# A change to a kernel

A Trainium2 kernel in Tile. Each change is traced through the code before it is run; then its result is given, and at the end why.

## The inputs

From the reference program:

~~~python
D_MODEL = 1024
BATCH = 1
SEQ = 256
DEPTH = 2
ATTN_HEADS = 8
ATTN_HEAD_DIM = 64
ATTN_WIDTH = ATTN_HEADS * ATTN_HEAD_DIM
MOBA_BLOCK = 256
MOBA_TOPK = 3
Q_CHUNK = 16
SGU_GROUPS = 8
SGU_WIDTH = 512
SGU_GROUP_DIM = SGU_WIDTH // SGU_GROUPS
SGU_CHUNK = 128
SSM_WIDTH = 512
SSM_GROUP_DIM = 16
SSM_GROUPS = SSM_WIDTH // SSM_GROUP_DIM
SSM_STATE = 64
N_BRANCHES = 3
OFF_K = ATTN_WIDTH
OFF_V = 2 * ATTN_WIDTH
OFF_SGU = 3 * ATTN_WIDTH
OFF_SSM = OFF_SGU + 2 * SGU_WIDTH
OFF_GATE = OFF_SSM + SSM_WIDTH
IN_COLS = OFF_GATE + N_BRANCHES * D_MODEL
D_FF_DENSE = 2816
N_EXPERTS = 8
TOP_K = 2
D_FF_EXPERT = 3584
N_DENSE = (DEPTH + 1) // 2
N_MOE = DEPTH // 2
DN_ALPHA = (2.0 * DEPTH) ** 0.25
DN_BETA = (8.0 * DEPTH) ** -0.25
LN_EPS = 1e-5
kernel_name = 'hybrid_moba_sgu_s5_moe_deepnorm'
~~~

The reference program's inputs, by name, type and shape:

~~~text
x: float32 [1, 256, 1024]
w_in: float32 [2, 1024, 6144]
gate_bias: float32 [2, 3, 1024]
sgu_ws: float32 [2, 8, 128, 128]
sgu_bias: float32 [2, 8, 128]
sgu_ln_g: float32 [2, 8, 64]
sgu_ln_b: float32 [2, 8, 64]
ssm_lam_re: float32 [2, 32, 64]
ssm_lam_im: float32 [2, 32, 64]
ssm_log_dt: float32 [2, 32]
ssm_b_re: float32 [2, 32, 64, 16]
ssm_b_im: float32 [2, 32, 64, 16]
ssm_c_re: float32 [2, 32, 16, 64]
ssm_c_im: float32 [2, 32, 16, 64]
ssm_d: float32 [2, 512]
ssm_w_glu: float32 [2, 512, 512]
ssm_b_glu: float32 [2, 512]
p_attn: float32 [2, 512, 1024]
p_sgu: float32 [2, 512, 1024]
p_ssm: float32 [2, 512, 1024]
w_out: float32 [2, 1024, 1024]
ln1_g: float32 [2, 1024]
ln1_b: float32 [2, 1024]
ffn_w_gate: float32 [1, 1024, 2816]
ffn_w_up: float32 [1, 1024, 2816]
ffn_w_down: float32 [1, 2816, 1024]
moe_router: float32 [1, 1024, 8]
moe_router_bias: float32 [1, 8]
moe_w_gate: float32 [1, 8, 1024, 3584]
moe_w_up: float32 [1, 8, 1024, 3584]
moe_w_down: float32 [1, 8, 3584, 1024]
ln2_g: float32 [2, 1024]
ln2_b: float32 [2, 1024]
~~~

## The kernel

This version passes the check below. Parts that the changes do not touch are left out, as marked.

~~~python
import contextlib
import itertools
import math
import numpy as np
import concourse.bass as bass
import concourse.tile as tile
from concourse import mybir
# ... lines 8 to 13 stand in the diff
PSUM = bass.MemoryType.PSUM
L = 2
D = 1024
T = 256
NE = 8
ALPHA = (2.0 * L) ** 0.25
# ... lines 20 to 29 left out
def host_layouts(i):
    f = {k: np.asarray(v) for k, v in i.items()}
    ca = np.ascontiguousarray
    o = {}
    x = f["x"][0]
    o["xT"] = ca(x.T.reshape(8, 128, 256).transpose(1, 0, 2).reshape(128, 2048))
    o["xt"] = ca(x.reshape(2, 128, 1024))
    w = f["w_in"].reshape(L, 8, 128, 12, 512)
    def st(w, n):
        w = w.reshape(L, 8, 128, n, 2, 2, 128)
        return ca(w.transpose(0, 3, 4, 2, 5, 1, 6).reshape(L, n, 2, 128, 2048))
    def mv(w, n):
        w = w.reshape(L, 2, 4, 128, n, 512)
        return ca(w.transpose(0, 4, 1, 3, 2, 5).reshape(L, n, 2, 128, 2048))
    o["w_st"] = st(w[:, :, :, [0, 1, 3, 5, 6, 7, 8, 9, 10, 11]].reshape(L, 8, 128, 5120), 10)
    o["w_mv"] = mv(w[:, :, :, [2, 4]], 2)
    p = np.stack([f["p_attn"], f["p_sgu"], f["p_ssm"]], 1)
    p = p.reshape(L, 3, 4, 128, 2, 2, 256)
    o["p"] = ca(p.transpose(0, 1, 4, 3, 5, 2, 6).reshape(L, 3, 2, 128, 2048))
    o["w_out"] = mv(f["w_out"].reshape(L, 8, 128, 2, 512), 2)
    g = f["ssm_w_glu"].reshape(L, 4, 128, 2, 256)
    o["w_glu"] = ca(g.transpose(0, 2, 3, 1, 4).reshape(L, 128, 2048))
    def hp(a):
        a = a.reshape((L, 16, 2) + a.shape[2:])
        a = a.transpose((2, 3, 0, 1) + tuple(range(4, a.ndim)))
        return a.reshape((128,) + a.shape[2:])
    c = np.zeros((128, C_N), np.float32)
    c[:, C_LRE:C_LRE + 32] = hp(f["ssm_lam_re"]).reshape(128, 32)
    c[:, C_LIM:C_LIM + 32] = hp(f["ssm_lam_im"]).reshape(128, 32)
    c[:, C_LDT:C_LDT + 32] = hp(np.broadcast_to(f["ssm_log_dt"][:, :, None], (L, 32, 64))).reshape(128, 32)
    d = f["ssm_d"].reshape(L, 16, 32).transpose(2, 0, 1).reshape(1, 32, 32)
    c[:, C_D:C_D + 32] = np.broadcast_to(d, (4, 32, 32)).reshape(128, 32)
    c[:, C_GB:C_GB + 48] = f["gate_bias"].reshape(L, 24, 128).transpose(2, 0, 1).reshape(128, 48)
    c[:, C_BG:C_BG + 8] = f["ssm_b_glu"].reshape(L, 4, 128).transpose(2, 0, 1).reshape(128, 8)
    g = f["sgu_ln_g"].reshape(L, 4, 128)
    c[:, C_SG:C_SG + 8] = g.transpose(2, 0, 1).reshape(128, 8)
# ... lines 66 to 68 left out
    o["s5"] = ca(s.reshape(4, 128, L, 4, 64).transpose(2, 3, 1, 0, 4).reshape(L, 4, 128, 256))
    o["wsT"] = ca(f["sgu_ws"].transpose(0, 3, 1, 2).reshape(L, 128, 1024))
    bs = f["sgu_bias"].reshape(L, 4, 2, 1, 128)
    o["bsT"] = ca(np.broadcast_to(bs, (L, 4, 2, 64, 128)).transpose(0, 2, 3, 1, 4).reshape(L, 128, 512))
    o["sgb"] = ca(f["sgu_ln_b"].reshape(L, 512))
    o["ln"] = ca(np.stack([f["ln1_g"], f["ln1_b"], f["ln2_g"], f["ln2_b"]], 1))
    g = np.stack([f["ffn_w_gate"][0], f["ffn_w_up"][0]], 0)
    for n, j in (("ffn_g0", 0), ("ffn_u0", 1)):
        o[n] = ca(g[j, :, 0:512].reshape(2, 4, 128, 512).transpose(0, 2, 1, 3).reshape(2, 128, 2048))
    g = g[:, :, 512:].reshape(2, 8, 128, 18, 128)
# ... lines 79 to 85 stand in the diff
    w = f["moe_w_down"][0].reshape(8, 7, 2, 2, 128, 1024)
    o["moe_d"] = ca(w.transpose(0, 1, 2, 4, 3, 5).reshape(8, 7, 2, 128, 2048))
    return o
# ... lines 89 to 95 stand in the diff
    def add(self, lane, name, gen):
        self.lanes.setdefault(lane, []).append((name, gen))
        self.hold.setdefault(lane, 0.0)
    def _step(self, lane):
        q = self.lanes[lane]
# ... lines 101 to 103 left out
        except StopIteration:
            self.done.add(name)
# ... lines 106 to 111 left out
    def advance(self, budget, us):
# ... lines 113 to 115 left out
        while spent < budget:
            live = [k for k, q in self.lanes.items() if q and self.hold[k] <= 0]
            if not live:
                break
# ... lines 120 to 122 left out
    def finish(self, name):
        lane = next((k for k, q in self.lanes.items() if any(n == name for n, _ in q)), None)
        n = 0
        while lane is not None and name not in self.done:
# ... lines 127 to 131 left out
class K:
    LOOK = 3
    def __init__(self, nc, tc, a, ctx, taps=None, stop=None):
        self.nc, self.tc, self.a, self.taps, self.stop = nc, tc, a, taps or {}, stop
        e = ctx.enter_context
        self.cp = e(tc.tile_pool(name="cp", bufs=1))
        self.wp = e(tc.tile_pool(name="wp", bufs=WB))
# ... lines 139 to 144 stand in the diff
        if name in self.taps:
            if ap.dtype != F32:
                ap = ap.bitcast(F32)
            self.nc.sync.dma_start(self.a[name], ap)
    def g4(self, name, dt=F32):
        return self.gp.tile([128, 1024], dt, tag="g4", name=name)
    def big(self, name):
        return self.wx.tile([128, 2048], F32, tag="wx", name=name)
    def mm(self, name):
        return self.mp.tile([128, 512], F32, tag="mm", name=name)
    def ax(self, name):
        return self.axp.tile([128, 512], F32, tag="ax", name=name)
    def hl(self, h, l, src, scale=None):
        if scale is None:
            self.nc.scalar.activation(h, src, AF.Copy)
            self.nc.vector.tensor_tensor(l, src, h.bitcast(F32), op=OP.subtract)
        else:
            self.nc.scalar.activation(h, src, AF.Copy, scale=scale)
            self.nc.vector.scalar_tensor_tensor(l, src, scale, h.bitcast(F32), op0=OP.mult, op1=OP.subtract)
    def halves(self, src, nm):
        box = []
        def quarter(j):
            def get():
                if not box:
                    kind = next(self.seq) if self.seq else "w"
                    if kind == "g":
                        box.extend(self.g4(nm) for _ in range(2))
# ... lines 172 to 177 left out
                return box[j]
            return get
        return quarter(0), quarter(1)
    def split(self, u):
# ... lines 182 to 198 stand in the diff
                self.side.finish(name)
            for f in u.before:
                f()
            u.mm(*(u.of or u).hl)
            if late is not None:
                late()
            late = u.after
            credit -= u.cost
            credit -= self.side.advance(credit, u.us)
        if late is not None:
            late()
    def prod_st(self, o, wh, wl, nk, ncol, c0, xh, xl, t=slice(0, 256)):
        mm = self.nc.tensor.matmul
        for k in range(nk):
            s = slice(k * ncol + c0, k * ncol + c0 + 128)
            x = slice(k * 256 + t.start, k * 256 + t.stop)
# ... lines 215 to 217 left out
    def prod_mv(self, o, xh, xl, xs, wh, wl, ws, first, last):
        mm = self.nc.tensor.matmul
        n = len(xs)
        for k in range(n):
            mm(o, xh[:, xs[k]], wh[:, ws[k]], start=first and k == 0, stop=False)
            mm(o, xh[:, xs[k]], wl[:, ws[k]], start=False, stop=False)
            mm(o, xl[:, xs[k]], wh[:, ws[k]], start=False, stop=last and k == n - 1)
    def st_units(self, src, nm, after):
        out = []
        for h in range(2):
            qs = self.halves(src[h], nm)
            box = []
            for j in range(2):
                def mm(wh, wl, j=j, box=box):
                    if j == 0:
                        box.append(self.mm(nm))
                    self.prod_st(box[0][:, 256 * j:256 * j + 256], wh, wl, 8, 128, 0, self.XTH, self.XTL)
# ... lines 235 to 238 left out
    def mv_units(self, blocks, xh, xl, by_quarter=False):
        first, second = [], []
        for src, nm, after in blocks:
            qs = [q for h in range(2) for q in self.halves(src[h], nm)]
            ps = {}
            for c, out in ((0, first), (1, second)):
                for q in range(4):
                    def mm(wh, wl, c=c, q=q, nm=nm, ps=ps):
                        if q == 0:
                            ps[c] = self.mm(nm)
                        xs = []
                        for k in (2 * q, 2 * q + 1):
                            x_h, c0 = xh(k)
                            x_l, _ = xl(k)
                            xs.append(slice(c0 + 128 * c, c0 + 128 * c + 128))
                        ws = [slice(0, 512), slice(512, 1024)]
                        self.prod_mv(ps[c], x_h, x_l, xs, wh, wl, ws, q == 0, q == 3)
                    def aft(c=c, ps=ps, after=after):
                        after(ps[c], c)
                    of = first[len(second)] if c else None
                    out.append(Unit(qs[q], mm, aft if q == 3 else None, us=1.29, of=of))
# ... lines 260 to 262 left out
    def consts(self):
        nc, cp, a = self.nc, self.cp, self.a
        G = nc.gpsimd
        cst = cp.tile([128, C_N], F32, name="cst")
        G.dma_start(cst, a["cst"])
        self.cst = cst
        ones = cp.tile([128, 128], F32, name="ones")
        G.memset(ones, 1.0)
        self.ones = ones
        ident = cp.tile([128, 128], F32, name="ident")
        G.affine_select(out=ident, in_=ones, pattern=[[-1, 128]], compare_op=OP.is_equal,
                        fill=0.0, base=0, channel_multiplier=1)
        self.ident = ident
        mask = cp.tile([128, 384], F32, name="mask")
        G.memset(mask, 0.0)
        for o in (0, 256):
            G.affine_select(out=mask[:, o:o + 128], in_=mask[:, o:o + 128], pattern=[[-1, 128]],
                            compare_op=OP.is_ge, fill=-1e30, base=0, channel_multiplier=1)
# ... lines 281 to 291 left out
    def s5_tiny(self):
        nc, cp = self.nc, self.cp
        V = nc.vector
        n = [0, 0]
        tn = self.g4("tn")
        def t(k=None):
# ... lines 298 to 300 left out
            if k:
                return cp.tile([128, 32], F32, name=k)
# ... lines 303 to 411 left out
    def s5(self, l):
        nc = self.nc
        V = nc.vector
# ... lines 415 to 430 left out
        for g in range(2):
            py = self.ax("py2")
            p4 = py.rearrange("p (l b c) -> p l b c", l=2, b=4)
            for j in range(2):
                lo = 2 * g + j
# ... lines 436 to 446 left out
    def s5_tables(self, l):
        G = self.nc.gpsimd
        q = slice(16 * l, 16 * l + 16)
        ct, st = self.g4("ct"), self.g4("st")
        tmp = self.g4("ttmp")
# ... lines 452 to 455 left out
        for k in range(6):
            er = self.E[k][0][:, q, None].to_broadcast([128, 16, n])
            ei = self.E[k][1][:, q, None].to_broadcast([128, 16, n])
            t1 = tmp[:, 0:16 * n].rearrange("p (q c) -> p q c", c=n)
            t2 = tmp[:, 512:512 + 16 * n].rearrange("p (q c) -> p q c", c=n)
            lo, hi = slice(0, n), slice(n, 2 * n)
# ... lines 462 to 508 left out
    def s5_block(self, l, b, bc):
        nc = self.nc
        V = nc.vector
# ... lines 512 to 514 left out
        t1, t2 = (pr_[:, 256 * i:256 * i + 256].rearrange("p (q m i) -> p q m i", q=4, m=4) for i in range(2))
# ... lines 516 to 568 left out
        for lo in range(3):
# ... lines 570 to 574 left out
    def s5_scan(self, l, b, ct, st):
        nc = self.nc
        V = nc.vector
# ... lines 578 to 580 left out
        pp = self.ax("pp")
# ... lines 582 to 589 left out
        t1, t2, dec = (tq[:, 256 * i:256 * i + 256] for i in range(3))
# ... lines 591 to 596 left out
        V.tensor_tensor(t1, pr, cs, op=OP.mult)
        V.tensor_tensor(t2, pi, sn, op=OP.mult)
        V.tensor_tensor(vr, t1, t2, op=OP.add)
        yield 1.2
        V.tensor_tensor(t1, pi, cs, op=OP.mult)
        V.tensor_tensor(t2, pr, sn, op=OP.mult)
        V.tensor_tensor(vi, t1, t2, op=OP.subtract)
        yield 1.0
        V.tensor_tensor_scan(xr, dec, vr, 0.0, op0=OP.mult, op1=OP.add)
        V.tensor_tensor_scan(xi, dec, vi, 0.0, op0=OP.mult, op1=OP.add)
        yield 0.8
        V.tensor_tensor(t1, xr, cs, op=OP.mult)
        V.tensor_tensor(t2, xi, sn, op=OP.mult)
        V.tensor_tensor(vr, t1, t2, op=OP.subtract)
        yield 1.0
        V.tensor_tensor(t1, xr, sn, op=OP.mult)
        V.tensor_tensor(t2, xi, cs, op=OP.mult)
        V.tensor_tensor(vi, t1, t2, op=OP.add)
        yield 1.0
        yield -3.5
        py = self.ax("py")
# ... lines 618 to 627 left out
    def sgu(self, l):
        nc = self.nc
        V, G = nc.vector, nc.gpsimd
# ... lines 631 to 633 left out
        G.affine_select(out=w3, in_=w3, pattern=[[0, 8], [1, 128]], compare_op=OP.is_ge, fill=0.0,
                        base=0, channel_multiplier=-1)
# ... lines 636 to 640 left out
        V.tensor_tensor(bs, bs, pb, op=OP.add)
        yield 0.6
        z4 = zv.rearrange("p (a d) -> p a d", d=64)
        st = self.sp.tile([128, 4, 16], F32, tag="sst", name="sst")
# ... lines 645 to 683 left out
    def sgu_loads(self, l):
        G = self.nc.gpsimd
        self.wsT = self.g4("wsT")
        G.dma_start(self.wsT, self.a["wsT"][l])
        sgb = self.g4("sgb")
        self.sgb, self.bs = sgb[:, 0:512], sgb[:, 512:1024]
        G.dma_start(self.sgb, self.a["sgb"][l:l + 1].to_broadcast([128, 512]))
        G.dma_start(self.bs, self.a["bsT"][l])
    def attention(self, l):
        nc = self.nc
        V = nc.vector
        qT, kT, v = self.q, self.k, self.v
        yh, yl = self.g4("yah", F32R), self.g4("yal", F32R)
        st = self.sp.tile([128, 4, 16], F32, tag="ast", name="ast")
        cols = ((0, 128), (128, 384))
        for hp in range(4):
            pss = []
            for e in range(2):
                r = slice(64 * e, 64 * e + 64)
                ps = self.ax("ps")
# ... lines 704 to 708 left out
            s = self.sp.tile([128, 2, 384], F32, tag="s", name="s", bufs=1)
            for e in range(2):
                for c, (a, b) in enumerate(cols):
                    i = 4 * hp + 2 * e + c
                    V.tensor_tensor_reduce(out=s[:, e, a:b], in0=pss[e][:, a:b], in1=self.mask[:, a:b], scale=1.0,
                                           scalar=-3e38, op0=OP.add, op1=OP.max, accum_out=st[:, 0, i:i + 1])
            h4 = slice(4 * hp, 4 * hp + 4)
            V.tensor_scalar(st[:, 1, h4], st[:, 0, h4], -0.125, None, op0=OP.mult)
            yield 1.2
            for e in range(2):
                for c, (a, b) in enumerate(cols):
                    i = 4 * hp + 2 * e + c
                    nc.scalar.activation(s[:, e, a:b], s[:, e, a:b], AF.Exp, bias=st[:, 1, i:i + 1],
                                         scale=0.125, accum_out=st[:, 2, i:i + 1])
            yield 0.1
            V.reciprocal(st[:, 3, h4], st[:, 2, h4])
            for e in range(2):
                for c, (a, b) in enumerate(cols):
                    i = 4 * hp + 2 * e + c
                    nc.scalar.activation(s[:, e, a:b], s[:, e, a:b], AF.Copy, scale=st[:, 3, i:i + 1])
            yield 0.1
            yield -5.0
            sT = self.sp.tile([128, 2, 384], F32, tag="sT", name="sT", bufs=1)
            pts = []
            for e in range(2):
                pt = self.ax("ptr")
                for j in range(3):
                    nc.tensor.transpose(pt[:, 128 * j:128 * j + 128], s[:, e, 128 * j:128 * j + 128], self.ident)
# ... lines 737 to 740 left out
            py = self.ax("pya")
            for e in range(2):
                h = 2 * hp + e
                r = slice(64 * e, 64 * e + 64)
# ... lines 745 to 747 left out
            s = slice(256 * hp, 256 * hp + 256)
            if self.taps:
                yt = self.sp.tile([128, 256], F32, tag="yt", name="yt", bufs=1)
                V.tensor_copy(yt, py[:, 0:256])
                self.tap(f"d_ya{l}_{hp}", yt)
            self.hl(yh[:, s], yl[:, s], py[:, 0:256])
            yield 0.4
        self.ya = (yh, yl)
    def ln_params(self, l, n):
        g, b = self.g4("lng"), self.g4("lnb")
# ... lines 758 to 776 stand in the diff
        tl = self.XTL.rearrange("p (k t) -> p k t", k=8)
        for g in range(2):
            pt = self.ax("xtp")
            for j in range(4):
                k = 4 * g + j
                nc.tensor.transpose(pt[:, 128 * j:128 * j + 128], self.X[c][:, 128 * k:128 * k + 128], self.ident)
            p3 = pt.rearrange("p (k t) -> p k t", k=4)
            o = (slice(None), slice(4 * g, 4 * g + 4), slice(128 * c, 128 * c + 128))
            self.hl(th[o], tl[o], p3)
    def z_load(self, c):
        z = self.g4(f"z{c}")
        self.nc.gpsimd.dma_start(z, self.xd[c])
        return z
# ... lines 790 to 798 stand in the diff
        self.tap(f"d_{'xf'[n]}{l}_{c}", x)
    def mixer(self, l):
        nc, a = self.nc, self.a
        V = nc.vector
        side = self.side
        units = []
# ... lines 805 to 813 left out
        def u_after(ps, h):
# ... lines 815 to 818 left out
            if h == 1:
                self.have.add(f"u{l}")
        units += self.mv_units([(a["w_mv"][l, 1], "zv", to("zv", AF.Gelu_apprx_tanh)),
                                (a["w_mv"][l, 0], "v", to("v", AF.Copy))], xt(self.XTH), xt(self.XTL), l == 0)
        if l:
            units[5].before.append(lambda: self.x_transpose(1))
        units += self.st_units(a["w_st"][l, 3], "u", u_after)
        units += self.st_units(a["w_st"][l, 0], "q", to("q", AF.Copy))
        units += self.st_units(a["w_st"][l, 1], "k",
                               to("k", AF.Copy, lambda: side.add("B", f"attn{l}", self.attention(l))))
        units += self.st_units(a["w_st"][l, 2], "zu",
                               to("zu", AF.Gelu_apprx_tanh, lambda: side.add("C", f"sgu{l}", self.sgu(l))))
# ... lines 831 to 844 left out
        def project(b, get, first, name):
            out = []
            qs = [q for h in range(2) for q in self.halves(a["p"][l, b, h], f"p{b}")]
            for j in range(4):
                box = []
                def mm(wh, wl, box=box):
                    y = get()
                    o = self.mm("pp")
                    box.append(o)
                    for t in range(2):
                        self.prod_st(o[:, 256 * t:256 * t + 256], wh, wl, 4, 256, 128 * t, y[0], y[1])
                def after(j=j, box=box):
                    if j == 0 and first:
                        self.mg = [self.g4("mg0"), self.g4("mg1")]
                    s = slice(512 * (j % 2), 512 * (j % 2) + 512)
                    g, m = gate[b, j // 2][:, s], self.mg[j // 2][:, s]
                    if first:
                        V.scalar_tensor_tensor(m, g, 1.0, box[0], op0=OP.add, op1=OP.mult)
                    else:
                        V.scalar_tensor_tensor(g, g, 1.0, box[0], op0=OP.add, op1=OP.mult)
                        V.tensor_tensor(m, m, g, op=OP.add)
                out.append(Unit(qs[j], mm, after, cost=0.6 if first else 1.2))
            out[0].pre = (name,)
            return out
        units += gates(1) + gates(0) + gates(2)
        units += project(1, lambda: self.yb, True, f"sgu{l}")
        units += project(0, lambda: self.ya, False, f"attn{l}")
        qs = self.halves(a["w_glu"][l], "wg")
        for j2 in range(2):
            box = []
            def mm(wh, wl, box=box):
                o = self.mm("pg")
                box.append(o)
                for t in range(2):
                    self.prod_st(o[:, 256 * t:256 * t + 256], wh, wl, 4, 256, 128 * t, *self.gin)
            def after(j2=j2, box=box):
# ... lines 881 to 883 left out
                s = slice(512 * j2, 512 * j2 + 512)
# ... lines 885 to 889 left out
                V.scalar_tensor_tensor(self.sg[:, s], self.sg[:, s], 1.0, self.yc[:, s], op0=OP.add, op1=OP.mult)
                self.tap(f"d_ycg{l}_{j2}", self.sg[:, s])
                self.hl(self.yg[0][:, s], self.yg[1][:, s], self.sg[:, s], scale=0.5)
            units.append(Unit(qs[j2], mm, after, cost=1.2))
        units[-2].pre = (f"s5{l}",)
        units += project(2, lambda: self.yg, False, "none")
        mh, ml = [], []
        self.z = [None, None]
        def wo_pre():
            for h in range(2):
                mh.append(self.g4(f"mh{h}", F32R))
                ml.append(self.g4(f"ml{h}", F32R))
                self.hl(mh[h], ml[h], self.mg[h], scale=0.5)
                self.tap(f"d_mg{l}_{h}", self.mg[h])
            self.ln_params(l, 0)
# ... lines 905 to 912 left out
                if h == 1:
                    self.norm(l, 0, c)
            return after
        wo = self.mv_units([(a["w_out"][l, h], "wo", wo_after(h)) for h in range(2)],
# ... lines 917 to 923 stand in the diff
    def ffn(self, l):
        nc, a = self.nc, self.a
        V = nc.vector
        hth, htl = [], []
        units = []
# ... lines 929 to 936 left out
        def turn(c):
# ... lines 938 to 940 left out
            pt = self.ax("fpt")
            for j in range(4):
                nc.tensor.transpose(pt[:, 128 * j:128 * j + 128], sgs[c][:, 128 * j:128 * j + 128], self.ident)
            h, lo = (z[0].rearrange("p (k t) -> p k t", k=4)[:, :, 128 * c:128 * c + 128] for z in (hth, htl))
            self.hl(h, lo, pt.rearrange("p (k t) -> p k t", k=4))
        xt = lambda t: (lambda k: (t, 256 * k))
        units += self.mv_units([(a["ffn_g0"], "fg", g_after), (a["ffn_u0"], "fu", u_after)],
                               xt(self.XTH), xt(self.XTL))
        units[5].before.append(lambda: self.x_transpose(1))
        units[11].before.append(lambda: turn(0))
        def gu(i):
# ... lines 952 to 954 left out
            for n in range(2):
                def mm(wh, wl, n=n):
                    if n == 0:
                        box.append(self.mm("f"))
                    self.prod_st(box[0][:, 256 * n:256 * n + 256], wh, wl, 8, 128, 0, self.XTH, self.XTL)
                def after():
# ... lines 961 to 963 left out
                    sg = self.sp.tile([128, 256], F32, tag="sg", name="sg")
                    nc.scalar.activation(sg, box[0][:, 0:256], AF.Silu)
                    V.tensor_tensor(sg, sg, box[0][:, 256:512], op=OP.mult)
                    s = slice(256 * (i % 4), 256 * (i % 4) + 256)
                    self.hl(hth[i // 4][:, s], htl[i // 4][:, s], sg)
                out.append(Unit(qs[n], mm, after if n else None, cost=0.7 * n))
            return out
        for i in range(4, 22):
            units += gu(i)
        units[18].before.append(lambda: turn(1))
        ps = {}
        self.z = [None, None]
        def d_mm(wh, wl, k, c):
            if k == 0 and c == 0:
                self.ln_params(l, 1)
# ... lines 979 to 982 left out
            for h in range(2):
                x = slice(256 * (k % 4) + 128 * c, 256 * (k % 4) + 128 * c + 128)
                self.prod_mv(ps[c, h], hth[k // 4], htl[k // 4], [x], wh, wl, [slice(512 * h, 512 * h + 512)],
# ... lines 986 to 991 left out
        for i in range(11):
            qs = self.halves(a["ffn_d"][i], "fd")
            for j in range(2):
                k = 2 * i + j
                if k < 16:
                    def mm(wh, wl, k=k):
                        for c in range(2):
                            d_mm(wh, wl, k, c)
                    units.append(Unit(qs[j], mm))
                else:
                    u = Unit(qs[j], lambda wh, wl, k=k: d_mm(wh, wl, k, 0),
                             (lambda: d_after(0)) if k == 21 else None, us=1.29)
                    units.append(u)
                    tail.append(Unit(None, lambda wh, wl, k=k: d_mm(wh, wl, k, 1),
# ... lines 1006 to 1046 stand in the diff
        V.tensor_tensor(tmp, lg, t2, op=OP.mult)
        V.tensor_reduce(vv[:, 1], tmp, axis=AX.X, op=OP.add)
        V.tensor_tensor(vv[:, 1], vv[:, 1], vv[:, 0], op=OP.subtract)
        nc.scalar.activation(vv[:, 2], vv[:, 1], AF.Exp)
        V.tensor_scalar(vv[:, 3], vv[:, 2], 1.0, None, op0=OP.add)
        V.reciprocal(vv[:, 3], vv[:, 3])
# ... lines 1053 to 1063 stand in the diff
        nc = self.nc
        G, cp = nc.gpsimd, self.cp
# ... lines 1066 to 1074 stand in the diff
        self.lt8 = rc[:, 384:448].rearrange("p (e f) -> p e f", e=8)
# ... lines 1076 to 1084 stand in the diff
        nc = self.nc
        V = nc.vector
        pe = self.mo.tile([128, 2, 128], F32R, tag="pe", name="pe")
        for c in range(2):
            V.tensor_scalar(pe[:, c], self.slots[:, base:base + 128], self.pos[:, c, e:e + 1], None,
                            op0=OP.is_equal)
        yield 0.3
        yield -1.3
        rows = self.g4("xer")
        for g in range(2):
            ps = self.ax("pxe")
            for i, src in enumerate((self.Xh, self.Xl)):
                for c in range(2):
                    nc.tensor.matmul(ps, pe[:, c], src[c][:, 512 * g:512 * g + 512], start=i == 0 and c == 0,
                                     stop=i == 1 and c == 1)
            nc.scalar.activation(rows[:, 512 * g:512 * g + 512], ps, AF.Copy)
            yield -2.6
        xe = self.g4("xeh", F32R), self.g4("xel", F32R)
        for g in range(2):
            ps = self.ax("pxt")
            for j in range(4):
                k = 4 * g + j
                nc.tensor.transpose(ps[:, 128 * j:128 * j + 128], rows[:, 128 * k:128 * k + 128], self.ident)
            s = slice(512 * g, 512 * g + 512)
# ... lines 1109 to 1114 stand in the diff
            nc.tensor.transpose(ps[:, 128 * c:128 * c + 128], pef[:, c], self.ident)
        for c in range(2):
            nc.tensor.matmul(ps[:, 256:257], pef[:, c], self.we[:, c, e:e + 1], start=c == 0, stop=c == 1)
        pt = self.mo.tile([128, 256], F32R, tag="pt", name="pt")
        nc.scalar.activation(pt, ps[:, 0:256], AF.Copy)
        ws = self.mo.tile([128, 1], F32, tag="ws", name="ws")
        nc.scalar.activation(ws, ps[:, 256:257], AF.Copy)
        self.xe[base, e] = (xe[0], xe[1], pt, ws)
        yield 0.1
    def experts(self, base, start=None):
        nc, a = self.nc, self.a
        V = nc.vector
        acc = {}
        hsd, thd = {}, {}
        def up(e, f, n):
# ... lines 1130 to 1133 left out
            for q in range(4):
                def mm(wh, wl, q=q):
                    if n == 0 and q == 0 and f == 2 and e + 1 < NE:
                        self.side.add("A", f"ga{base}{e + 1}", self.gather(e + 1, base))
                    if q == 0:
                        box.append(self.mm(nm))
                    x = self.xe[base, e]
                    xs = [slice(128 * k, 128 * k + 128) for k in (2 * q, 2 * q + 1)]
                    self.prod_mv(box[0], x[0], x[1], xs, wh, wl, [slice(0, 512), slice(512, 1024)], q == 0, q == 3)
                def after():
                    if n == 0:
                        hs = self.mo.tile([128, 512], F32, tag="hs", name="hs")
# ... lines 1146 to 1151 left out
            if f == 0 and n == 0 and e > 0:
                out[0].pre = (f"ga{base}{e}",)
            return out
        def turn(e, f):
            pt = self.ax("pht")
            for j in range(4):
                nc.tensor.transpose(pt[:, 128 * j:128 * j + 128], hsd[e, f][:, 128 * j:128 * j + 128], self.ident)
            t = self.g4("thl", F32R)
            thd[e, f] = t
            self.hl(t[:, 0:512], t[:, 512:1024], pt)
        def down(e, f):
            out = []
            qs = [q for h in range(2) for q in self.halves(a["moe_d"][e, f, h], "moe_d")]
            for q in range(4):
                def mm(wh, wl, q=q):
                    if q == 0 and f == 0:
                        acc[e] = [self.da.tile([128, 512], F32, tag=f"da{h}", name=f"da{h}") for h in range(2)]
                    t = thd[e, f]
                    for h in range(2):
                        self.prod_mv(acc[e][h], t[:, 0:512], t[:, 512:1024], [slice(128 * q, 128 * q + 128)], wh, wl,
                                     [slice(512 * h, 512 * h + 512)], f == 0 and q == 0, f == 6 and q == 3)
                out.append(Unit(qs[q], mm, (lambda: finish(e)) if f == 6 and q == 3 else None, us=1.29))
            return out
        def finish(e):
            self.side.add("A", f"sc{base}{e}", self.scatter(acc[e], *self.xe[base, e][2:4]))
        units = []
        blocks = [(e, f) for e in range(NE) for f in range(7)]
        for i, (e, f) in enumerate(blocks):
            g, u = up(e, f, 0), up(e, f, 1)
            if i:
                p = blocks[i - 1]
                g[2].before.append(lambda p=p: turn(*p))
                units += g + u + down(*p)
            else:
                units += g + u
# ... lines 1187 to 1194 stand in the diff
        nc = self.nc
        V = nc.vector
        ys = []
        for h in range(2):
            y = self.g4("y", F32R)
            yh, yl = y[:, 0:512], y[:, 512:1024]
            nc.scalar.activation(yh, acc[h], AF.Copy, scale=ws)
            V.scalar_tensor_tensor(yl, acc[h], ws, yh.bitcast(F32), op0=OP.mult, op1=OP.subtract)
# ... lines 1203 to 1205 left out
        for c in range(2):
            for h in range(2):
                yh, yl = ys[h]
                ps = self.ax("psc")
                nc.tensor.matmul(ps, pt[:, 128 * c:128 * c + 128], yh, start=True, stop=False)
                nc.tensor.matmul(ps, pt[:, 128 * c:128 * c + 128], yl, start=False, stop=True)
                s = slice(512 * h, 512 * h + 512)
                V.tensor_tensor(self.sum[c][:, s], self.sum[c][:, s], ps, op=OP.add)
                yield 0.6
                yield -2.6
    def moe_start(self, dense):
# ... lines 1217 to 1239 stand in the diff
                self.side.finish(name)
    def run(self):
        nc, tc = self.nc, self.tc
        side = self.side
        self.scr, self.xe = {}, {}
        self.scr["x"] = nc.dram_tensor("scr_x", (2, 128, 1024), F32, kind="Internal").ap()
# ... lines 1246 to 1251 stand in the diff
        self.wx = e(tc.tile_pool(name="wx", bufs=4))
        dense = contextlib.ExitStack()
        d = dense.enter_context
        self.axp = d(tc.tile_pool(name="ax", bufs=4, space=PSUM))
        self.sp = d(tc.tile_pool(name="sp", bufs=2))
        self.XTH, self.XTL = self.big("XTH").bitcast(F32R), self.big("XTL").bitcast(F32R)
        xT = self.wp.tile([128, 2048], F32, tag="wf", name="xT")
        for h in range(2):
            s = slice(1024 * h, 1024 * h + 1024)
            nc.sync.dma_start(xT[:, s], self.a["xT"][:, s])
            self.hl(self.XTH[:, s], self.XTL[:, s], xT[:, s])
# ... lines 1263 to 1269 left out
        def start(u, lane, name, gen):
            u.before.append(lambda: side.add(lane, name, gen))
# ... lines 1272 to 1275 left out
        f0[8].before.append(lambda: self.s5_load(1))
# ... lines 1277 to 1282 left out
        units = m0 + f0 + m1
        if self.stop:
            self.stream({"m0": m0, "f0": m0 + f0, "m1": units}[self.stop], rate)
# ... lines 1286 to 1289 left out
            self.seq = itertools.chain("xx" + "g" * PG + "wwwwxx", itertools.cycle("xxwwwwxx"))
            for u in moe[:2 * (6 + PG)]:
                u.src()
        m1[-10].before.append(preload)
# ... lines 1294 to 1309 stand in the diff
    from concourse.bass_utils import run_bass_kernel_spmd
    nc = bacc.Bacc("TRN2", target_bir_lowering=False, num_devices=1)
    arrays = host_layouts(inputs)
    a = {n: nc.dram_tensor(n, v.shape, mybir.dt.from_np(v.dtype), kind="ExternalInput").ap()
# ... lines 1314 to 1319 left out
    return r.results[0]["out"].reshape(1, T, D)
~~~

## The check

Each version is built for the chip and then run in the instruction-level simulator with its race detector on. The run must end, and the outputs must be finite and agree with the reference within bounds. A version can fail by a data race, a semaphore race, a deadlock, NaN or inf, wrong values, a read of memory that it has not written, or a refusal by the build. The simulator fills memory that was never written with NaN and refuses most reads of bytes that still belong to an earlier tile. Tile gives a tile its slot at its first write; tiles of one tag take their slots in the order in which the code first writes them, while other ready work may be reordered; a deadlock over slots is found when the kernel is built.

## Change 1, to the kernel above

~~~diff
--- before.py
+++ after.py
@@ -8,6 +8,7 @@
 F32 = mybir.dt.float32
 F32R = mybir.dt.float32r
 I32 = mybir.dt.int32
+BF16 = mybir.dt.bfloat16
 AF = mybir.ActivationFunctionType
 OP = mybir.AluOpType
 AX = mybir.AxisListType
@@ -79,7 +80,7 @@
     o["ffn_gu"] = ca(g.transpose(3, 2, 0, 1, 4).reshape(18, 128, 2048))
     o["ffn_d"] = ca(f["ffn_w_down"][0].reshape(11, 2, 128, 1024).transpose(0, 2, 1, 3).reshape(11, 128, 2048))
     o["rt"] = ca(f["moe_router"][0].reshape(8, 128, 8).transpose(1, 0, 2).reshape(128, 64))
-    o["rb"] = ca(f["moe_router_bias"].reshape(1, 8))
+    o["rb"] = ca(f["moe_router_bias"].reshape(8, 1))
     for n, k in (("moe_g", "moe_w_gate"), ("moe_u", "moe_w_up")):
         w = f[k][0].reshape(8, 2, 4, 128, 7, 512)
         o[n] = ca(w.transpose(0, 4, 1, 3, 2, 5).reshape(8, 7, 2, 128, 2048))
@@ -89,7 +90,7 @@
 class Unit:
     def __init__(self, src, mm, after=None, us=2.57, cost=0.0, of=None):
         self.src, self.mm, self.after, self.us, self.cost, self.of = src, mm, after, us, cost, of
-        self.pre, self.before, self.flush, self.hl = (), [], False, None
+        self.pre, self.before, self.flush, self.start, self.hl = (), [], False, None, None
 class Side:
     def __init__(self):
         self.lanes, self.hold, self.turn, self.done = {}, {}, 0, set()
@@ -139,6 +140,7 @@
         self.side = Side()
         self.have = set()
         self.ctx = ctx
+        self.st = [None, None]
         self.seq = None
         e(tc.manual_schedule())
     def tap(self, name, ap):
@@ -182,17 +184,27 @@
         src = u.src()
         u.hl = (self.g4("wh", F32R), self.g4("wl", F32R))
         self.hl(*u.hl, src)
+    def split_next(self):
+        u = self.units[self.nxt]
+        self.nxt += 1
+        if u.of is None:
+            self.split(u)
+        return 1.13 * (u.of is None)
     def stream(self, units, rate):
-        n = len(units)
-        nxt, late, credit = 0, None, 0.0
+        late, credit = None, 0.0
+        self.units, self.nxt = units, 0
         for i, u in enumerate(units):
             credit = min(credit + u.us * rate(i), 3.0)
-            while nxt < min(n, i + self.LOOK + 1):
-                if units[nxt].of is None:
-                    self.split(units[nxt])
-                    credit -= 1.13
-                nxt += 1
-            if late is not None and (u.flush or u.pre):
+            if late is not None and u.flush:
+                late()
+                late = None
+            if u.start is not None:
+                u.start()
+            while self.nxt < min(len(units), i + self.LOOK + 1):
+                if units[self.nxt].start is not None and self.nxt > i:
+                    break
+                credit -= self.split_next()
+            if late is not None and u.pre:
                 late()
                 late = None
             for name in u.pre:
@@ -758,19 +770,20 @@
         for t, i in ((g, 2 * n), (b, 2 * n + 1)):
             self.nc.gpsimd.dma_start(t, self.a["ln"][l, i:i + 1, :].to_broadcast([128, 1024]))
         self.gb = (g, b)
-    def ln(self, z, out):
+    def stats(self, st, z, h):
+        self.nc.vector.bn_stats(st[:, h], z[:, 512 * h:512 * h + 512])
+    def ln(self, z, out, st):
         nc = self.nc
         V, G = nc.vector, nc.gpsimd
         gb = self.gb
-        st = self.sp.tile([128, 2, 6], F32, tag="bn", name="bn")
-        for h in range(2):
-            V.bn_stats(st[:, h], z[:, 512 * h:512 * h + 512])
         mv = self.sp.tile([128, 4], F32, tag="mv", name="mv")
         V.bn_aggr(mv[:, 0:2], st)
         G.tensor_scalar(mv[:, 2:3], mv[:, 1:2], EPS, None, op0=OP.add)
         G.tensor_tensor(mv[:, 3:4], mv[:, 2:3], self.mhalf, op=OP.pow)
-        V.scalar_tensor_tensor(z, z, mv[:, 0:1], gb[0], op0=OP.subtract, op1=OP.mult)
-        V.scalar_tensor_tensor(out, z, mv[:, 3:4], gb[1], op0=OP.mult, op1=OP.add)
+        for h in range(2):
+            s = slice(512 * h, 512 * h + 512)
+            V.scalar_tensor_tensor(z[:, s], z[:, s], mv[:, 0:1], gb[0][:, s], op0=OP.subtract, op1=OP.mult)
+            V.scalar_tensor_tensor(out[:, s], z[:, s], mv[:, 3:4], gb[1][:, s], op0=OP.mult, op1=OP.add)
     def x_transpose(self, c):
         nc = self.nc
         th = self.XTH.rearrange("p (k t) -> p k t", k=8)
@@ -790,9 +803,12 @@
     def residual(self, c, h, ps):
         z = self.z[c][:, 512 * h:512 * h + 512]
         self.nc.vector.scalar_tensor_tensor(z, z, ALPHA, ps, op0=OP.mult, op1=OP.add)
+        if h == 0:
+            self.st[c] = self.sp.tile([128, 2, 6], F32, tag="bn", name="bn")
+        self.stats(self.st[c], self.z[c], h)
     def norm(self, l, n, c):
         x = self.g4(f"X{c}")
-        self.ln(self.z[c], x)
+        self.ln(self.z[c], x, self.st[c])
         self.X[c] = x
         if (l, n) != (1, 0):
             self.nc.gpsimd.dma_start(self.scr["x"][c], x)
@@ -917,7 +933,10 @@
                            lambda k: (mh[k // 4], 256 * (k % 4)), lambda k: (ml[k // 4], 256 * (k % 4)))
         wo[0].flush = True
         wo[0].before.append(wo_pre)
-        wo[13].before.append(lambda: self.x_transpose(0))
+        wo[12].before.append(lambda: self.x_transpose(0))
+        if l == 1:
+            wo[13].before.append(lambda: self.x_rows(0))
+            wo[14].before.append(lambda: self.route(0))
         units += wo
         units[20].before.append(lambda: self.sgu_loads(l))
         return units
@@ -1006,41 +1025,50 @@
                                      (lambda: d_after(1)) if k == 21 else None, us=1.29, of=u))
         tail[4].before.append(lambda: self.x_transpose(0))
         return units + tail
-    def route(self):
+    def route(self, c):
         nc = self.nc
-        V, G, cp = nc.vector, nc.gpsimd, self.cp
-        T3 = lambda n, dt=F32: cp.tile([128, 2, 8], dt, name=n)
-        lg, rank, t1, t2, sel, tmp, we, pos = (T3(n) for n in ("lg", "rank", "top1", "top2", "sel", "rtmp", "we",
-                                                               "pos"))
-        self.we, self.pos = we, pos
-        cmp_, eq = self.cmp
-        vv = cp.tile([128, 4, 2], F32, name="vv")
+        V, cp = nc.vector, self.cp
+        if c == 0:
+            T3 = lambda n: cp.tile([128, 2, 8], F32, name=n)
+            self.lg, self.rank, self.sel, self.pos, self.rtmp = (T3(n) for n in ("lg", "rank", "sel", "pos", "rtmp"))
+            self.selb = cp.tile([128, 2, 8], BF16, name="selb")
+        lg, rank, sel = self.lg[:, c], self.rank[:, c], self.sel[:, c]
+        cmp_, eq = (z[:, c] for z in self.cmp)
         ps = self.ax("plg")
-        for c in range(2):
-            xs = [slice(256 * k + 128 * c, 256 * k + 128 * c + 128) for k in range(8)]
-            ws = [slice(8 * k, 8 * k + 8) for k in range(8)]
-            self.prod_mv(ps[:, 8 * c:8 * c + 8], self.XTH, self.XTL, xs, self.rh, self.rl, ws, True, True)
-        V.tensor_tensor(lg, ps[:, 0:16].rearrange("p (c e) -> p c e", c=2),
-                        self.rb[:, None, :].to_broadcast([128, 2, 8]), op=OP.add)
-        for c in range(2):
-            me = lg[:, c, :, None].to_broadcast([128, 8, 8])
-            ot = lg[:, c, None, :].to_broadcast([128, 8, 8])
-            V.tensor_tensor(cmp_[:, c], ot, me, op=OP.is_gt)
-            V.tensor_tensor(eq[:, c], ot, me, op=OP.is_equal)
-            V.tensor_tensor(eq[:, c], eq[:, c], self.lt8, op=OP.mult)
+        mm = nc.tensor.matmul
+        for k in range(8):
+            x = slice(256 * k + 128 * c, 256 * k + 128 * c + 128)
+            w = slice(8 * k, 8 * k + 8)
+            mm(ps[0:8, 0:128], self.rh[:, w], self.XTH[:, x], start=k == 0, stop=False)
+            mm(ps[0:8, 0:128], self.rh[:, w], self.XTL[:, x], start=False, stop=False)
+            mm(ps[0:8, 0:128], self.rl[:, w], self.XTH[:, x], start=False, stop=k == 7)
+        V.tensor_scalar(self.lT[:, c], ps[0:8, 0:128], self.rb, None, op0=OP.add)
+        pl = self.ax("plt")
+        nc.tensor.transpose(pl[:, 0:8], self.lT[:, c], self.ident[0:8, 0:8])
+        V.tensor_copy(lg, pl[:, 0:8])
+        me = lg[:, :, None].to_broadcast([128, 8, 8])
+        ot = lg[:, None, :].to_broadcast([128, 8, 8])
+        V.tensor_tensor(eq, ot, me, op=OP.is_equal)
+        V.tensor_tensor(cmp_, ot, me, op=OP.is_gt)
+        V.tensor_tensor(eq, eq, self.lt8, op=OP.mult)
         V.tensor_tensor(cmp_, cmp_, eq, op=OP.add)
         V.tensor_reduce(rank, cmp_, axis=AX.X, op=OP.add)
+        V.tensor_scalar(self.selb[:, c], rank, 2.0, None, op0=OP.is_lt)
         V.tensor_scalar(sel, rank, 2.0, None, op0=OP.is_lt)
-        V.tensor_scalar(t1, rank, 0.0, None, op0=OP.is_equal)
+        V.tensor_scalar(self.rtmp[:, c], sel, -1e4, 1e4, op0=OP.mult, op1=OP.add)
         pp = self.ax("ppos")
-        mm = nc.tensor.matmul
-        mm(pp[:, 0:8], self.before, sel[:, 0], start=True, stop=True)
-        mm(pp[:, 8:16], self.before, sel[:, 1], start=True, stop=False)
-        mm(pp[:, 8:16], self.ones, sel[:, 0], start=False, stop=True)
-        mm(pp[:, 16:24], self.ones, sel[:, 0], start=True, stop=False)
-        mm(pp[:, 16:24], self.ones, sel[:, 1], start=False, stop=True)
-        V.tensor_scalar(tmp, sel, -1e4, 1e4, op0=OP.mult, op1=OP.add)
-        V.tensor_tensor(pos, pp[:, 0:16].rearrange("p (c e) -> p c e", c=2), tmp, op=OP.add)
+        mm(pp[:, 0:8], self.before, self.selb[:, c], start=True, stop=c == 0)
+        if c == 1:
+            mm(pp[:, 0:8], self.one16, self.selb[:, 0], start=False, stop=True)
+        V.tensor_tensor(self.pos[:, c], pp[:, 0:8], self.rtmp[:, c], op=OP.add)
+    def route_weights(self):
+        nc = self.nc
+        V, cp = nc.vector, self.cp
+        T3 = lambda n: cp.tile([128, 2, 8], F32, name=n)
+        t1, t2, self.we = T3("top1"), T3("top2"), T3("we")
+        lg, tmp, sel = self.lg, self.rtmp, self.sel
+        vv = cp.tile([128, 4, 2], F32, name="vv")
+        V.tensor_scalar(t1, self.rank, 0.0, None, op0=OP.is_equal)
         V.tensor_tensor(t2, sel, t1, op=OP.subtract)
         V.tensor_tensor(tmp, lg, t1, op=OP.mult)
         V.tensor_reduce(vv[:, 0], tmp, axis=AX.X, op=OP.add)
@@ -1053,11 +1081,12 @@
         V.tensor_tensor(vv[:, 2], vv[:, 2], vv[:, 3], op=OP.mult)
         V.tensor_tensor(t1, t1, vv[:, 3, :, None].to_broadcast([128, 2, 8]), op=OP.mult)
         V.tensor_tensor(t2, t2, vv[:, 2, :, None].to_broadcast([128, 2, 8]), op=OP.mult)
-        V.tensor_tensor(we, t1, t2, op=OP.add)
-        cnt = cp.tile([128, 8], F32, name="cnt")
-        V.tensor_copy(cnt, pp[:, 16:24])
+        V.tensor_tensor(self.we, t1, t2, op=OP.add)
+        pp = self.ax("pcnt")
+        for c in range(2):
+            nc.tensor.matmul(pp[:, 0:8], self.one16, self.selb[:, c], start=c == 0, stop=c == 1)
         mx = cp.tile([128, 1], F32, name="mx")
-        V.tensor_reduce(mx, cnt, axis=AX.X, op=OP.max)
+        V.tensor_reduce(mx, pp[:, 0:8], axis=AX.X, op=OP.max)
         self.most = cp.tile([128, 1], I32, name="most")
         V.tensor_copy(self.most, mx)
     def route_consts(self):
@@ -1066,9 +1095,10 @@
         rc = self.g4("rc")
         rt = rc[:, 704:768]
         self.cmp = [rc[:, o:o + 128].rearrange("p (c e f) -> p c e f", c=2, e=8) for o in (448, 576)]
+        self.lT = rc[0:8, 768:1024].rearrange("p (c t) -> p c t", c=2)
         G.dma_start(rt, self.a["rt"])
-        self.rb = cp.tile([128, 8], F32, name="rb")
-        G.dma_start(self.rb, self.a["rb"].to_broadcast([128, 8]))
+        self.rb = cp.tile([8, 1], F32, name="rb")
+        G.dma_start(self.rb, self.a["rb"])
         self.rh = cp.tile([128, 64], F32R, name="rh")
         self.rl = cp.tile([128, 64], F32R, name="rl")
         self.hl(self.rh, self.rl, rt)
@@ -1076,9 +1106,12 @@
         G.memset(self.lt8, 1.0)
         G.affine_select(out=self.lt8, in_=self.lt8, pattern=[[1, 8], [-1, 8]], compare_op=OP.is_gt, fill=0.0,
                         base=0, channel_multiplier=0)
-        self.before = rc[:, 0:128]
-        G.affine_select(out=self.before, in_=self.ones, pattern=[[1, 128]], compare_op=OP.is_gt, fill=0.0, base=0,
+        before = rc[:, 0:128]
+        G.affine_select(out=before, in_=self.ones, pattern=[[1, 128]], compare_op=OP.is_gt, fill=0.0, base=0,
                         channel_multiplier=-1)
+        self.before, self.one16 = (cp.tile([128, 128], BF16, name=n) for n in ("before", "one16"))
+        G.tensor_copy(self.before, before)
+        G.tensor_copy(self.one16, self.ones)
         self.slots = rc[:, 128:384]
         G.iota(self.slots, pattern=[[1, 256]], base=0, channel_multiplier=0, allow_small_or_imprecise_dtypes=True)
     def gather(self, e, base):
@@ -1109,6 +1142,7 @@
             self.hl(xe[0][:, s], xe[1][:, s], ps)
             yield 0.6
             yield -5.2
+        yield 0.0
         ps = self.ax("ppt")
         pef = pe.bitcast(F32)
         for c in range(2):
@@ -1187,8 +1221,7 @@
         p = blocks[-1]
         d = down(*p)
         d[0].before.append(lambda: turn(*p))
-        if start is not None:
-            units[0].before.append(start)
+        units[0].start = start
         d[0].flush = units[0].flush = True
         return units + d
     def scatter(self, acc, pt, ws):
@@ -1217,23 +1250,28 @@
         nc = self.nc
         V = nc.vector
         self.x_transpose(1)
-        self.route()
-        self.Xh, self.Xl, self.sum = [], [], []
-        for c in range(2):
-            h, lo, s = self.g4(f"Xh{c}", F32R), self.g4(f"Xl{c}", F32R), self.g4(f"sum{c}")
-            self.hl(h, lo, self.X[c])
-            V.tensor_scalar(s, self.X[c], ALPHA, None, op0=OP.mult)
-            self.Xh.append(h)
-            self.Xl.append(lo)
-            self.sum.append(s)
+        self.x_rows(1)
+        self.split_next()
+        self.route(1)
         dense.close()
         e = self.ctx.enter_context
         self.axp = e(self.tc.tile_pool(name="ax2", bufs=2, space=PSUM, reuse_waits="tile"))
         self.da = e(self.tc.tile_pool(name="da", bufs=1, space=PSUM, reuse_waits="tile"))
         self.mo = e(self.tc.tile_pool(name="mo", bufs=2, reuse_waits="tile"))
         self.sp = self.mo
-        for _ in self.gather(0, 0):
-            pass
+        for i, c in enumerate(self.gather(0, 0)):
+            if c == 0.0:
+                self.route_weights()
+                self.sum = [self.g4(f"sum{c}") for c in range(2)]
+                for c in range(2):
+                    V.tensor_scalar(self.sum[c], self.X[c], ALPHA, None, op0=OP.mult)
+            elif i == 1:
+                self.split_next()
+    def x_rows(self, c):
+        h, lo = self.g4(f"Xh{c}", F32R), self.g4(f"Xl{c}", F32R)
+        self.hl(h, lo, self.X[c])
+        self.Xh.append(h)
+        self.Xl.append(lo)
     def drain(self):
         for q in self.side.lanes.values():
             for name, _ in list(q):
@@ -1246,6 +1284,7 @@
         self.scr["s5"] = nc.dram_tensor("scr_s5", (4, 128, 2560), F32, kind="Internal").ap()
         self.xd = self.a["xt"]
         self.X = [None, None]
+        self.Xh, self.Xl = [], []
         e = self.ctx.enter_context
         self.mp = e(tc.tile_pool(name="mp", bufs=4, space=PSUM))
         self.gp = e(tc.tile_pool(name="gp", bufs=GB - bool(self.taps)))
@@ -1294,16 +1333,19 @@
         units += moe
         self.stream(units, rate)
         self.drain()
+        self.ln_params(1, 1)
         most = nc.values_load(self.most[0:1, 0:1], min_val=0, max_val=T)
         with tc.If(most > 128):
             for _ in self.gather(0, 128):
                 pass
             self.stream(self.experts(128), lambda i: BE)
             self.drain()
-        self.ln_params(1, 1)
         for c in range(2):
             o = self.g4(f"out{c}")
-            self.ln(self.sum[c], o)
+            st = self.mo.tile([128, 2, 6], F32, tag="bn", name="bn")
+            for h in range(2):
+                self.stats(st, self.sum[c], h)
+            self.ln(self.sum[c], o, st)
             nc.sync.dma_start(self.a["out"][128 * c:128 * c + 128, :], o)
 def kernel(**inputs):
     import concourse.bacc as bacc
~~~

### Trace

1. Hunks in order.
 - `BF16` is added; host `rb` becomes (8, 1).
 - `Unit` gains `start`; `self.st` is added.
 - `split_next` and `stream` hold a shared index `self.nxt`, stop the lookahead at a unit with `start`, and move the flush ahead of it.
 - `ln` takes statistics made in `residual`, tag "bn", and works by halves.
 - `wo[12..14]` transpose, make Xh0/Xl0 in g4, and run `route(0)`.
 - `route` is per chunk with transposed logits and bf16 count matmuls; `route_weights` is split off.
 - `rc` gains `lT` at columns 768:1024; `before` and `one16` become bf16 tiles in cp; `gather` gains `yield 0.0`.
 - `moe_start` interleaves; `ln_params(1, 1)` moves ahead of the `If`; the final `ln` makes its own stats.

2. `stream`, first trips. At i=0, `self.nxt` is 0 and the loop splits 0..3. A middle trip splits i+3. Near the MoE, let s be the index of the unit with `start`. At i=s-3 the loop reaches nxt=s and breaks, because `start is not None and self.nxt > i`. It breaks the same way until i=s. At i=s `u.start()` runs with nxt=s. `moe_start` calls `split_next` once directly and once at gather step 1, so s and s+1 are split. The loop then splits s+2 and s+3. Unit s has its `hl` before `u.mm(*(u.of or u).hl)`. The last trip is bounded by `len(units)`.

3. Does `moe_start` need the last norm first? `units[0].flush` is true, so `late()` runs before `u.start()`. That late is the after of the last `wo` unit, whose printed part calls `self.norm(l, 0, c)`. X[1] therefore exists before `x_transpose(1)` and `x_rows(1)`.

4. Timing of the early work. `wo` has two blocks, hence 8 units for c=0 and then 8 for c=1 (the joining lines 260 to 262 are left out). The c=0 norm is the after of `wo[7]`, run as late after the matmuls of `wo[8]`. `wo[12]` transposes X[0], `wo[13]` splits it into Xh0/Xl0, and `wo[14]` routes it. All three follow the write. `wo` reads mh and ml rather than XTH, and the Tile dependencies order older XTH readers against the new write. The call of `route_consts` is left out; nothing printed places it late.

5. Logit matmul. `mm(ps[0:8, 0:128], self.rh[:, w], self.XTH[:, x], ...)` has K=128, M=8, N=128, both operands float32r. For k=0 the first of three products has start; k=7 has stop on its third. One group lies in one bank, 512 bytes wide. The output is logits transposed, [8, 128]. The bias `self.rb` is [8, 1], one value per partition, which matches the expert now on that axis. The DMA source is (8, 1), so the shapes agree.

6. `lT` takes `rc[0:8, 768:1024]`, viewed as [8, 2, 128]. Neighbours in rc: before 0:128, slots 128:384, lt8 384:448, cmp 448:576 and 576:704, rt 704:768. No overlap; the tile is 1024 wide. The vector engine writes `lT[:, c]` before the transpose reads it. The transpose takes [8, 128] with an [8, 8] identity and gives [128, 8], fp32 in PSUM, and `tensor_copy(lg, pl[:, 0:8])` evacuates exactly those columns.

7. Ranking. `cmp_` and `eq` are [128, 8, 8] for chunk c; `lt8` is 1 where e-f>0. The rank counts greater logits and equal ones with a lower index, as formerly. Both `sel` and `selb` take rank<2; 0 and 1 are exact in bf16.

8. Positions. For c=0 a single matmul has start and stop. For c=1, `before` with selb[1] starts, and `one16` with `selb[:, 0]` adds the total of chunk 0. selb[0] was written by `route(0)`. Sums accumulate in fp32 PSUM, at most 256, hence exact. Both operands are bf16. GpSimd writes `before` and `one16` by `tensor_copy` from SBUF sources, touching no PSUM. `rtmp` adds 1e4 for unselected tokens, as before.

9. When are `we`, `sum` and `most` first read? Gather yields are 0: 0.3, 1: -1.3, 2 and 3: -2.6, 4 to 7: 0.6 and -5.2 in pairs, 8: 0.0, then 0.1. Step 0 reads only `pos` and `slots`. The matmuls read Xh and Xl for both chunks, appended in the order 0, 1. At the 0.0 yield `route_weights` writes `self.we`, and only afterwards does gather read `self.we[:, c, e:e + 1]`. No other yield equals 0.0. Rebinding `c` inside the loop does no harm, as enumerate sets it again. The sums precede any scatter.

10. `route_weights` uses `self.rtmp` as scratch after both `pos` reads, and Tile tracks that write-after-read. The count group on "pcnt" starts at c=0 and stops at c=1; `tensor_reduce` takes one PSUM input. The PSUM total is mp 4 + ax2 2 + da 2 = 8 banks. "pcnt" rotates through 2 slots; the previous "pxt" tiles are already read by `hl`.

11. Closing `dense` frees ax and the dense sp. The route(1) tiles come earlier in the code. The "bn" tiles of `self.st` are last read in norm(1, 0, 1), which step 3 puts earlier. The final `ln` takes "bn" from `self.mo`. Two "bn" slots suffice, since each c allocates once and is read by its norm. The ffn lines calling `residual` are partly left out; `h == 0` must precede h=1, as it does for `wo`.

12. Does splitting `ln` by halves spoil the statistics? `stats` runs right after each residual half is written, and `bn_aggr` reads both before `z[:, s]` is overwritten. The result is the same arithmetic.

13. g4 slots. At `wo[4]` to `wo[7]` live tiles are 8 pairs (16), mh/ml 4, z 2, gb 2 and rc 1: 25 plus preloaded raw tiles, which the passing version also held. At `wo[13]` only pairs 5 to 7 (6) remain, with mh/ml 4, z 1, gb 2, rc, X0 and the new rows 2: 17 plus preloads. That is lower, so Xh0/Xl0 cannot run short.

14. The moved `ln_params` keeps two slots across the `If`. Live there: rc, four rows, two sums, lng, lnb = 9; two xe sets and rows 5; four weight pairs 8; thl and y about 4: about 26. The preload string is consumed by then. GB is left out; step 13 already requires 25 plus two per "g", so with at least one such entry the pool holds 27. This is close but fits, and is the one count not fully printed.

15. The added `yield 0.0` in lane A is neither a hold nor a cost; `_step` is partly left out, and a generator always advances past it. Growth in cp is two 256-byte tiles and small ones, less `cnt`; small.

16. Weighing: every new name has its writer first, shapes and dtypes agree, and accumulation groups stand alone in their banks. The riskiest new access is `self.we` read in gather after `yield 0.0`, closed by `if c == 0.0: self.route_weights()`. Residual doubt lies in the slots held across the `If`. The forecast is a pass.

Verdict before the run: it passes the check (chance of passing: 80 in 100).

### Result

The version deadlocked.

~~~text
DeadlockException: Deadlock detected!
Tile xer_16408 (needed by I-16404, BassTileConditionalBlock from kernel.py::1338) is waiting for a slot of tag 'g4' of pool 'gp' (bufs=31); only 9 of that tag's slots are held (by Xh0_7586, Xh1_7679, Xl0_7587, Xl1_7680, lnb_16387, lng_16386, rc_7413, sum0_7800, sum1_7801), but this control-flow block can't start until as many are free as its body uses.
If the tiles on a line above must be live at the same time, raise bufs= for their tag or give some of them another tag.
  line 1358, in kernel: with tile.TileContext(nc) as tc:
~~~

## Trying a fix

The message says that `xer_16408` waits for a "g4" slot while only 9 of 31 are held, because the `If` block starts only when as many are free as its body uses. The holders are `Xh0`, `Xl0`, `Xh1`, `Xl1`, `rc`, `sum0`, `sum1`, `lng` and `lnb`, which leaves 22. The last two come from `self.ln_params(1, 1)`, which the change moved ahead of `tc.If(most > 128)`; the final `ln` reads them after the block. Formerly 7 were held and 24 were free, so the body likely needs 23 or 24. Step 14 made a total of about 26 from estimates. A repair has to free those two slots over the block. Returning this one call does so; the rows, sums and `rc` are all read inside the body.

~~~diff
--- before.py
+++ after.py
@@ -1334,5 +1334,4 @@
         self.stream(units, rate)
         self.drain()
-        self.ln_params(1, 1)
         most = nc.values_load(self.most[0:1, 0:1], min_val=0, max_val=T)
         with tc.If(most > 128):
@@ -1341,4 +1340,5 @@
             self.stream(self.experts(128), lambda i: BE)
             self.drain()
+        self.ln_params(1, 1)
         for c in range(2):
             o = self.g4(f"out{c}")
~~~

Seven slots stay held across the block and 24 are free, as in the passing version, and the body allocates the same "g4" tiles as before. `lng` and `lnb` are then written before the final `ln` reads `self.gb`. The patch adds no tile. What remains is a fault that the deadlock hid, in the transposed routing, the bf16 counts or the early rows; steps 5 to 9 hold on the printed lines, so a pass is likely. Chance of passing: 88 in 100.

The patched version passed the check.

The run confirms that the block starts once `lng` and `lnb` are first written behind it, and bounds what it asks for to 23 or 24 slots if the other seven holders are unchanged. The patch cures the fault for the check; it was not run on a chip. It gives up only the early load of the norm parameters, one line of the change. The message names two other remedies, a larger `bufs=` or another tag for some of the tiles; neither was tried.

## Why change 1 failed

The rule that decides the case is in the message and follows from Tile scheduling an `If` as one discrete unit: here the slots of the tag that the body needs besides those of the rows, sums and `rc`, which it reads, must be free at the block's entry. A tile written before the block and read behind it counts against that need where the body never touches it. Before change 1 the call stood behind the block, and the two parameter tiles were not yet written at its entry.

On a chip. The build stops while the instructions are being ordered, so no program exists and nothing reaches a chip.

The trace in hindsight. Step 14 went wrong. It found the right place and the right nine held tiles, but added them to a guessed peak of 17 inside the body ("two xe sets and rows 5; four weight pairs 8; thl and y about 4"). Seventeen would have fitted the 22 free slots, so the guess was at least six short of what Tile asks for the block, and the step did not ask what must be free at the block's entry. The printed move alone showed two more g4 tiles held there, before a body of `gather` and `experts` that draws heavily on that tag; "close but fits" was no proof.

Its pool of 27 was a lower bound and holds, since the tag has 31 slots; the count of the body is what failed. Step 16 named these slots as the residual doubt and still forecast a pass. The patched version passed, so the other steps hid no second fault that this check finds.

To carry over. When a change puts a tile's first write ahead of a `tc.If` and its later use only behind the block, count that tile as held at the block's entry, and require the slots left in its tag to cover what the body still needs.
